# A change to a kernel

A Trainium2 kernel in raw Bass. Each change is traced through the code before it is run; then its result is given, and at the end why.

## The inputs

From the reference program:

~~~python
D_MODEL = 1024
BATCH = 1
SEQ = 256
DEPTH = 1
DEC_BATCH = 1
DEC_SEQ = 1024
PAST_LEN = 512
GRID_W = 64
N_HEADS = 8
N_KV_HEADS = 2
HEAD_DIM = 128
ROPE_THETA = 10000.0
ROT_PAIRS_PER_AXIS = HEAD_DIM // 4
Q_BLOCK = 128
GLA_HEADS = 4
GLA_DK = (D_MODEL // 2) // GLA_HEADS
GLA_DV = D_MODEL // GLA_HEADS
GLA_GATE_RANK = 16
GLA_GATE_NORM = 16.0
GLA_CHUNK = 64
N_EXPERTS = 16
EC_CAPACITY_FACTOR = 2
D_FF_EXPERT = D_MODEL
EPS = 1e-6
ATTN_Q = N_HEADS * HEAD_DIM
ATTN_KV = N_KV_HEADS * HEAD_DIM
GLA_K = GLA_HEADS * GLA_DK
GLA_V = GLA_HEADS * GLA_DV
IN_WIDTHS = (ATTN_Q, ATTN_KV, ATTN_KV, GLA_K, GLA_K, GLA_V, GLA_V, GLA_GATE_RANK, GLA_GATE_RANK, 2 * D_MODEL)
D_IN = sum(IN_WIDTHS)
kernel_name = "hybrid_diffusion_gqa_gla_ec_step"
_drawn_inputs = setup_inputs
def setup_inputs(seed: int = 0) -> dict:
    key = jax.random.key(seed)
    ks = jax.random.split(key, 40)
    nrm = lambda i, shape, s: jax.random.normal(ks[i], shape, jnp.float32) * s
    gain = lambda i, shape: 1.0 + nrm(i, shape, 0.05)
    L = DEPTH
    return {
        "x_prompt": nrm(0, (BATCH, SEQ, D_MODEL), 1.0),
        "x_sample": nrm(1, (DEC_BATCH, DEC_SEQ, D_MODEL), 1.0),
        "cache_k": nrm(2, (DEC_BATCH, L, N_KV_HEADS, PAST_LEN, HEAD_DIM), 1.0),
        "cache_v": nrm(3, (DEC_BATCH, L, N_KV_HEADS, PAST_LEN, HEAD_DIM), 1.0),
        "state_gla_fwd": nrm(4, (DEC_BATCH, L, GLA_HEADS, GLA_DK, GLA_DV), 0.5),
        "state_gla_bwd": nrm(5, (DEC_BATCH, L, GLA_HEADS, GLA_DK, GLA_DV), 0.5),
        "c": nrm(6, (DEC_BATCH, D_MODEL), 1.0),
        "c_ctx": nrm(7, (D_MODEL,), 1.0),
        "g_pre_mix": gain(8, (L, D_MODEL)),
        "g_post_mix": gain(9, (L, D_MODEL)),
        "g_pre_ffn": gain(10, (L, D_MODEL)),
        "g_post_ffn": gain(11, (L, D_MODEL)),
        "w_mod": nrm(12, (L, D_MODEL, 6 * D_MODEL), 0.5 * D_MODEL ** -0.5),
        "b_mod": nrm(13, (L, 6 * D_MODEL), 0.02),
        "w_in": nrm(14, (L, D_MODEL, D_IN), D_MODEL ** -0.5),
        "g_q": gain(15, (L, HEAD_DIM)),
        "g_k": gain(16, (L, HEAD_DIM)),
        "w_gk2_f": nrm(17, (L, GLA_GATE_RANK, GLA_K), GLA_GATE_RANK ** -0.5),
        "b_gk_f": nrm(18, (L, GLA_K), 0.1),
        "w_gk2_b": nrm(19, (L, GLA_GATE_RANK, GLA_K), GLA_GATE_RANK ** -0.5),
        "b_gk_b": nrm(20, (L, GLA_K), 0.1),
        "g_gla": gain(21, (L, GLA_DV)),
        "w_pa": nrm(22, (L, ATTN_Q, D_MODEL), ATTN_Q ** -0.5),
        "w_pg": nrm(23, (L, GLA_V, D_MODEL), GLA_V ** -0.5),
        "w_out": nrm(24, (L, D_MODEL, D_MODEL), D_MODEL ** -0.5),
        "w_router": nrm(25, (L, D_MODEL, N_EXPERTS), D_MODEL ** -0.5),
        "w1": nrm(26, (L, N_EXPERTS, D_MODEL, D_FF_EXPERT), D_MODEL ** -0.5),
        "w3": nrm(27, (L, N_EXPERTS, D_MODEL, D_FF_EXPERT), D_MODEL ** -0.5),
        "w2": nrm(28, (L, N_EXPERTS, D_FF_EXPERT, D_MODEL), D_FF_EXPERT ** -0.5),
    }
def setup_inputs(seed=0):
    import zlib
    import numpy as np
    out = dict(_drawn_inputs(seed))
    spreads = {}
    factors = {'state_gla_fwd': 8.0, 'state_gla_bwd': 4.52, 'g_post_ffn': 4.166, 'g_q': 4.767}
    for name, (base, spread) in spreads.items():
        noise = np.random.default_rng([zlib.crc32(name.encode()), seed]).standard_normal(out[name].shape)
        drawn = base * np.exp(spread * noise) if base else spread * noise
        out[name] = __import__('jax').numpy.asarray(drawn.astype(out[name].dtype))
    for name, factor in factors.items():
        out[name] = (out[name] * factor).astype(out[name].dtype)
    return out
~~~

## The kernel

This version passes the check below. Parts that the changes do not touch are left out, as marked.

~~~python
from contextlib import ExitStack
import concourse.bass as bass
from concourse import mybir
F32 = mybir.dt.float32
F32R = mybir.dt.float32r
U32 = mybir.dt.uint32
I32 = mybir.dt.int32
ALU = mybir.AluOpType
ACT = mybir.ActivationFunctionType
AX = mybir.AxisListType.X
ds = bass.ds
P = 128
D = 1024
KD = D // P
N_CTX, N_LAT, N_PAST = 256, 1024, 512
T_CTX, T_LAT = N_CTX // P, N_LAT // P
NT = T_CTX + T_LAT
N_TOK = N_CTX + N_LAT
HQ, HKV, HD = 8, 2, 128
GQ = HQ // HKV
GH, DK, DV, RANK, CHUNK = 4, 128, 256, 16, 64
GATE_NORM = 16.0
NE = 16
CAP_CTX, CAP_LAT = 2 * N_CTX // NE, 2 * N_LAT // NE
CAP = CAP_CTX + CAP_LAT
EPS = 1e-6
SCALE = float(HD) ** -0.5
GSCALE = float(DK) ** -0.5
BLK = 512
BANK = 512
C_Q, C_K, C_V = 0, 1024, 1280
C_QG, C_KG, C_VG, C_RG = 1536, 2048, 2560, 3584
C_LR = 4608
C_GA, C_GB = 4640, 5664
# ... lines 35 to 38 left out
        self.eng, self.sem, self.n, self.off = eng, sem, 0, None
# ... lines 40 to 51 left out
def build_program(nc, x_prompt, x_sample, cache_k, cache_v, state_gla_fwd, state_gla_bwd, c, c_ctx,
# ... lines 53 to 57 left out
    with ctx:
        sems = {}
        def S(name):
            if name not in sems:
                sems[name] = ctx.enter_context(nc.semaphore(name))
            return sems[name]
        def sb(name, shape, dt=F32):
            return ctx.enter_context(nc.sbuf_tensor(name, shape, dt))
        ps = ctx.enter_context(nc.psum_tensor("ps", [P, 8 * BANK], F32))
# ... lines 67 to 72 left out
        R3, R3r = both("R3", NT * D)
        RW, RWr = both("RW", 2 * KD * BLK)
# ... lines 75 to 84 left out
        gqk = sb("gqk", [P, 2, HD])
# ... lines 86 to 88 left out
        w_lr = sb("w_lr", [P, KD, 2 * RANK])
        wr = sb("wr", [P, KD * NE + P - NE])
        with nc.sbuf_tensor("WK", [P, WORK_N], F32) as WK:
# ... lines 92 to 95 left out
        HALF = N_LAT // 2
        NE2 = 3 * NE
# ... lines 98 to 103 stand in the diff
        Wslot.append(WK[:, 64:64 + KD * BLK].rearrange("p (k n) -> p k n", k=KD))
        def bank(b, n=BANK, parts=P):
            return ps[0:parts, b * BANK:b * BANK + n]
        used = [0]
        def work(n, at=None):
            if at is not None:
                used[0] = at
            o = used[0]
            used[0] += n
            assert used[0] <= WORK_N, used[0]
            return WK[:, o:o + n]
# ... lines 115 to 122 left out
        wmod, win = w_mod[0], w_in[0]
        wpa, wpg, wout = w_pa[0], w_pg[0], w_out[0]
        units = []
# ... lines 126 to 131 left out
        ma_u = len(units)
        for cb in range(2):
# ... lines 134 to 144 stand in the diff
        units += [[(wmod, 5 * D + u * BLK, BLK, 0)] for u in range(2)]
        w_ready, uses, tot = [], [], [0] * 5
# ... lines 147 to 154 left out
        w_full = [S(f"weights_landed_slot{s}") for s in range(5)]
        w_free = [S("weights_used_slot0"), S("weights_used_slot1")]
        def load_unit(sp, u):
            s = slot[u]
            if uses[u] > 0 and s >= 2:
                sp.wait_ge(S("mod_row_kept"), u - 1 if s < 4 else u)
            elif uses[u] > 0:
                sp.wait_ge(w_free[s], uses[u])
# ... lines 163 to 168 stand in the diff
                if e != me:
                    eng.wait_ge(stage_done[e], k)
        def end(eng, me, stages=1):
            eng.drain().then_inc(stage_done[me], stages)
        def gemm(pe, out, lhs, slot, width=BLK, off=0):
            for k in range(KD):
                m = pe.matmul(out, lhs(k), Wslot[slot][:, k, off:off + width], start=(k == 0), stop=(k == KD - 1))
            return m
# ... lines 177 to 182 left out
        vv = work(14 * 256).rearrange("p (b n) -> p b n", b=14)
# ... lines 184 to 191 left out
        def part(u):
            R, o = (R2, 2 * KD * BLK) if u < INTO_Q else (WK, 64 + KD * BLK)
# ... lines 194 to 197 left out
        INTO_Q = PRE + 3
# ... lines 199 to 202 left out
        nrm = [wk_[:, (1 + n) * BLK:(2 + n) * BLK] for n in range(2)]
# ... lines 204 to 218 left out
        def sp_front(sp):
# ... lines 220 to 242 left out
            ):
                sp.dma_start(dst, src, allow_slow_non_contiguous=True).then_inc(S("cache_landed"), 16)
# ... lines 245 to 247 left out
            load_unit(sp, PRE + 1)
            for t in range(T_CTX):
# ... lines 250 to 257 stand in the diff
            load_unit(sp, INTO_Q)
            load_unit(sp, q_u + 1)
# ... lines 260 to 306 left out
                    pe.wait_ge(S("tile_split"), min(n - 1, NT))
# ... lines 308 to 418 left out
                        act.activation(kT[0][:, g, 0:N_PAST], bank(6 + g), ACT.Copy).then_inc(S("tile_high"), 1)
# ... lines 420 to 451 left out
        def dve_front(dve, ch):
# ... lines 453 to 484 left out
                                  kT[0][:, :, cols].bitcast(F32), ALU.subtract).then_inc(S("tile_split"), 1)
# ... lines 486 to 492 left out
            for n, (u, t) in enumerate(qkv_steps):
# ... lines 494 to 507 left out
                if n >= 2:
# ... lines 509 to 515 stand in the diff
                    m = dve.scalar_tensor_tensor(nrm[n % 2][:, h * HD:(h + 1) * HD], src[:, h * HD:(h + 1) * HD], rsq[:, h:h + 1],
                                                 gqk[:, (1 if u == kv_u else 0), :], ALU.mult, ALU.mult)
# ... lines 518 to 542 left out
                        dve.wait_ge(S("tile_high"), g_ + 1)
                        m = dve.tensor_tensor(kT[1][:, g_, 0:N_PAST], bank(6 + g_), kT[0][:, g_, 0:N_PAST].bitcast(F32), ALU.subtract)
                    m.then_inc(S("tile_split"), 1)
# ... lines 546 to 569 left out
            act.activation(qst[g][0], R2[:, o:o + GQ * P] if isinstance(T, int) else R2[:, ds(o, GQ * P)], ACT.Copy).then_inc(S("tile_high"), 1)
        def stage_low(pool, T, g):
            o = T * D + g * GQ * P
            pool.wait_ge(S("tile_high"), T * HKV + (HKV + g + 1))
# ... lines 574 to 677 left out
        def act_attn(act, ch):
# ... lines 679 to 684 left out
            def keep_turned(T, k):
# ... lines 686 to 689 left out
                dst = pT[(k // 2) % 2]
# ... lines 691 to 699 left out
            def keep_out(T, q):
                act.wait_ge(S("values_weighed"), T * GQ + (q + 1))
                o = T * D + q * 2 * P
                dst = R2[:, o:o + 2 * P] if isinstance(T, int) else R2[:, ds(o, 2 * P)]
# ... lines 704 to 723 left out
        mix = R3[:, :].rearrange("p (t n) -> p t n", t=NT)
# ... lines 725 to 734 stand in the diff
            def gate_tile(t, cb):
# ... lines 736 to 738 left out
            def pe_merge(pe, behind=()):
# ... lines 740 to 742 left out
                for m, (v, t) in enumerate(steps_m):
                    pe.wait_ge(S("tile_split"), low0 + m + 1)
# ... lines 745 to 772 left out
                    act.activation(Tsplit[0][:, m % 2, :, :], stationary(m), ACT.Copy).then_inc(S("tile_high"), 1)
# ... lines 774 to 795 left out
                            act.wait_ge(S("tiles_merged"), n0 + NT)
# ... lines 797 to 799 left out
                        act.wait_ge(S("tiles_merged"), n0 + (v // 2) * NT + (t - 2))
# ... lines 801 to 803 left out
            def dve_merge(dve, ch, behind=()):
# ... lines 805 to 809 left out
                    dve.wait_ge(S("tile_high"), high0 + m + 1)
                    dve.tensor_tensor(Tsplit[1][:, m % 2, :, :], stationary(m), Tsplit[0][:, m % 2, :, :].bitcast(F32), ALU.subtract).then_inc(S("tile_split"), 1)
# ... lines 812 to 817 left out
                        dve.tensor_tensor(Wsplit[1][:, k, :], Wslot[slot[u]][:, k, :], Wsplit[0][:, k, :].bitcast(F32), ALU.subtract).then_inc(S("weights_split"), 1)
                tile_low(0)
                weights_low(0)
                for m, (v, t) in enumerate(steps_m):
                    if add and (v, t) == (0, NT - 1):
                        dve.wait_ge(S("gated_out_kept"), GH * NT)
# ... lines 824 to 831 left out
                    if v % 2 == 1:
                        cb = v // 2
                        dve.wait_ge(S("gates_made"), n0 + cb * NT + t + 1)
# ... lines 835 to 840 stand in the diff
                            i = dve.tensor_tensor(dst, dst, gate, ALU.add)
                        else:
                            i = dve.tensor_tensor(dst, gate, bank(m % 4), ALU.mult)
                        i.then_inc(S("tiles_merged"), 1)
# ... lines 845 to 853 left out
        def sp_ma(sp):
            begin(sp, "sp", 4)
            for u in range(ma_u + 1, ma_u + 4):
# ... lines 857 to 862 stand in the diff
        NCH = 3
# ... lines 864 to 879 stand in the diff
        B_ORD = list(range(NT - 1, T_CTX - 1, -1)) + list(range(T_CTX - 1, -1, -1))
        pairs = list(zip(F_ORD, B_ORD))
        NI = len(pairs)
# ... lines 883 to 885 left out
        def slot_of(i, d_):
            return int(pairs[i][d_] > pairs[i][1 - d_])
# ... lines 888 to 890 left out
        FRESH = [i for i in range(NI) if all(t not in pairs[q] for q in range(i) for t in pairs[i])]
        NF = len(FRESH)
        done_in = {t: max(i for i in range(NI) if t in pairs[i]) for t in range(NT)}
        v_order, r_order = [], []
# ... lines 895 to 902 stand in the diff
            return R2[:, h * 2 * N_TOK:(h + 1) * 2 * N_TOK].rearrange("p (a t n) -> p t a n", a=2, t=NT)
        def sp_gla(sp):
            begin(sp, "sp", 5)
            sp.wait_ge(S("gla_cleared"), 1)
            for c_ in range(3):
                o = c_ * 2 * RANK
                sp.dma_start(wg[o:o + RANK, 0, :], w_gk2_f[0]).then_inc(S("gate_weights_landed"), 16)
# ... lines 910 to 929 stand in the diff
            if g:
# ... lines 931 to 934 left out
            m.then_inc(S("gated_out_turned"), 1)
        def square_out(act, h, n):
            t, g = r_order[n], h * NT + n
            act.wait_ge(S("out_kept"), h * NI + done_in[t] + 1)
            if g >= 2:
                act.wait_ge(S("gated_out_turned"), g - 1)
            act.activation(on[n % 2].rearrange("p (a n) -> p a n", a=2), raw_out(h)[:, t, :, :], ACT.Square,
                           accum_out=gst[:, n % 2:n % 2 + 1]).then_inc(S("out_squared"), 1)
        def finish_out(dve, h, n):
            t, g, c = r_order[n], h * NT + n, n % 2
# ... lines 945 to 951 stand in the diff
            for a in range(2):
# ... lines 953 to 957 left out
        def pe_gla(pe):
# ... lines 959 to 969 left out
            def gate(h, n):
                c0, w = CH[n]
                if n:
                    pe.wait_ge(S("log_gates"), h * NCH + n)
                elif h:
                    pe.wait_ge(S("state_moved"), h * 2 * NI)
# ... lines 976 to 978 left out
            def query_key(h, n, a):
                c0, w = CH[n]
                if n == 0 and a == 0:
                    pe.wait_ge(w_full[gla_u % 2], w_ready[gla_u + 2 * h])
                if n == 0 and h:
# ... lines 984 to 989 stand in the diff
                    m = pe.matmul(bank((2 if n == 1 else 0) + a, w), Wslot[gla_u % 2][:, k, a * DK:(a + 1) * DK], hT[:, k, c0:c0 + w],
                                  start=(k == 0), stop=(k == KD - 1))
                m.then_inc(S("q_done") if a == 0 else S("k_done"), 1)
            def values(h, m_):
                t = v_order[m_]
                if m_ < 2:
# ... lines 996 to 1011 stand in the diff
                    pe.wait_ge(S("kd_kept"), h * NI + i)
                for d_ in range(2):
# ... lines 1014 to 1016 left out
            def intra(h, i):
                f = FRESH.index(i)
                if f == 0:
                    pe.wait_ge(S("q_gated"), h * NCH + 3)
# ... lines 1021 to 1027 left out
            def out(h, i):
                if i == 0:
                    pe.wait_ge(S("state_landed"), h * 32 + 32)
                if i in FRESH:
                    pe.wait_ge(S("intra_summed"), h * NF + FRESH.index(i) + 1)
                if h or i:
                    pe.wait_ge(S("out_kept"), h * NI + i)
                pe.wait_ge(S("state_moved"), h * 2 * NI + 2 * i + 1)
                for d_ in range(2):
# ... lines 1037 to 1043 stand in the diff
                        m = pe.matmul(ps[rows, o:o + DV], QE[d_][:, t * P + c_ * CHUNK:t * P + (c_ + 1) * CHUNK], Sst[d_][(2 * i + x) % 3],
                                      start=(i not in FRESH), stop=(x == 1 or i not in FRESH), skip_group_check=True)
# ... lines 1046 to 1052 stand in the diff
                    pe.wait_ge(S("state_moved"), h * 2 * NI + 2 * i)
                for x in range(2):
                    for d_ in range(2):
# ... lines 1056 to 1069 stand in the diff
                gate(h, 1)
                query_key(h, 0, 1)
# ... lines 1072 to 1075 left out
                query_key(h, 1, 1)
                if h:
# ... lines 1078 to 1085 stand in the diff
                    if j in FRESH:
                        intra(h, j)
# ... lines 1088 to 1099 left out
        def act_gla(act, ch):
# ... lines 1101 to 1105 left out
            def softplus(h, n):
                c0, w = CH[n]
# ... lines 1108 to 1113 left out
            def exps(h, n):
                c0, w = CH[n]
# ... lines 1116 to 1126 left out
                act.activation(gA[:, 1, c0:c0 + w], gA[:, 1, c0:c0 + w], ACT.Exp, scale=up).then_inc(S("exps_done"), 1)
            def keep_keys(h, i):
                act.wait_ge(S("kd_turned"), h * NI + i + 1)
                if i >= 2:
                    act.wait_ge(S("chunk_kv"), 2 * (h * NI + i - 1))
# ... lines 1132 to 1157 stand in the diff
                    for n in TAIL:
                        square(h - 1, n)
                exps(h, 0)
                softplus(h, 1)
# ... lines 1162 to 1169 stand in the diff
                    fill(h, j, 0)
                    fill(h, j, 1)
# ... lines 1172 to 1174 left out
        def pool_gla(pool, ch):
# ... lines 1176 to 1180 left out
            for g in range(GH * NT):
                c = g % 2
                pool.wait_ge(S("out_squared"), g + 1)
                if g >= 2:
# ... lines 1185 to 1195 stand in the diff
                cols = slice(c0, c0 + w)
                src = ps[:, 4 * BANK:6 * BANK].rearrange("p (d t) -> p d t", d=2)[:, :, 0:w]
                dve.wait_ge(S("softplus_done"), h * NCH + n + 1)
                m = dve.scalar_tensor_tensor(gB[:, :, cols], src, 0.0, gC[:, :, cols], ALU.min, ALU.subtract)
                m.then_inc(S("log_gates"), 1)
                dve.wait_ge(S("log_gates"), h * NCH + n + 1)
# ... lines 1202 to 1208 left out
            def gated(h, n):
                c0, w = CH[n]
# ... lines 1211 to 1216 left out
                dve.scalar_tensor_tensor(QE[1][:, cols], q, GSCALE, QE[1][:, cols], ALU.mult, ALU.mult).then_inc(S("q_gated"), 1)
# ... lines 1218 to 1220 left out
                dve.tensor_tensor(kDec[1][:, cols], k, kDec[1][:, cols], ALU.mult).then_inc(S("k_gated"), 1)
# ... lines 1222 to 1228 left out
            def states(h, i):
# ... lines 1230 to 1232 left out
                    dve.wait_ge(S("tile_out"), h * NI + i)
                dve.wait_ge(S("chunk_kv"), 2 * (h * NI + i + 1))
                for x in range(2):
                    if i + x >= 1:
                        dve.wait_ge(S("state_moved"), h * 2 * NI + 2 * i + x)
                    for d_ in range(2):
                        s_, c_ = 2 * i + x, chunks_of[d_][x]
                        at = 2 * pairs[i][d_] + c_
# ... lines 1241 to 1248 left out
            def keep_out(h, i):
                dve.wait_ge(S("tile_out"), h * NI + i + 1)
                dst = raw_out(h)[:, tiles_of(i), :, :]
                src = bank(6).rearrange("p (s a n) -> p s a n", s=2, a=2)
                if i not in FRESH:
                    dve.wait_ge(S("out_kept"), h * NI + i)
                    m = dve.tensor_tensor(dst, dst, src, ALU.add)
                else:
                    m = dve.tensor_copy(dst, src)
                m.then_inc(S("out_kept"), 1)
# ... lines 1259 to 1265 stand in the diff
                keep_turned_out(dve, ch, h, n)
            for h in range(GH):
# ... lines 1268 to 1276 left out
                gated(h, 1)
# ... lines 1278 to 1288 stand in the diff
                    if j in r_step:
# ... lines 1290 to 1299 stand in the diff
        pe_mb, act_mb, dve_mb = merge(mb_u, lambda t: ogT[:, :, t * P:(t + 1) * P], 1, 6, True)
        def pe_gla_mb(pe):
            pe.wait_ge(S("intra_masked"), GH * NF)
            pe.wait_ge(S("kd_kept"), GH * NI)
            pe.wait_ge(S("r_used"), GH * NT)
# ... lines 1305 to 1307 left out
        def act_gla_mb(act, ch):
            act.wait_ge(S("tile_out"), GH * NI)
            act.wait_ge(S("state_moved"), GH * 2 * NI)
# ... lines 1311 to 1314 left out
        def dve_gla_mb(dve, ch):
            def first(eng, chain):
# ... lines 1317 to 1327 stand in the diff
                load_unit(sp, u)
        mixT = [[R1r[:, (2 * n + s) * D:(2 * n + s + 1) * D].rearrange("p (k t) -> p k t", k=KD) for n in range(2)] for s in range(2)]
# ... lines 1330 to 1336 stand in the diff
        xh = [work(D) for _ in range(2)]
        sqo = work(D)
# ... lines 1339 to 1529 left out
                dve.tensor_tensor(wo_low[cb][:, k, :], wo_raw[cb][:, k, :], wo_high[cb][:, k, :].bitcast(F32), ALU.subtract).then_inc(S("weights_split"), 1)
# ... lines 1531 to 1746 left out
        xc = R2[:, 0:D].rearrange("p (e k c) -> p e k c", e=GE, k=KD)
        hidf = R2[:, D:2 * D]
# ... lines 1749 to 1756 stand in the diff
            return 2 * ((3 * e + i) % 2) + j
# ... lines 1758 to 1849 left out
                    pe.wait_ge(S("tile_split"), X_LOW + x_split(e))
# ... lines 1851 to 1855 left out
                        pe.wait_ge(S("tile_split"), X_LOW + hid_split(e, q // 2))
# ... lines 1857 to 1919 left out
                act.activation(x_parts[0], xf, ACT.Copy).then_inc(S("tile_high"), 1)
# ... lines 1921 to 1923 left out
                act.activation(hid_parts[0][:, 4 * h:4 * h + 4, :], src, ACT.Copy).then_inc(S("tile_high"), 1)
# ... lines 1925 to 2002 left out
                dve.wait_ge(S("tile_high"), X_HIGH + x_split(e))
                dve.tensor_tensor(x_parts[1], xf, x_parts[0].bitcast(F32), ALU.subtract).then_inc(S("tile_split"), 1)
            def hid_low(e, h):
                dve.wait_ge(S("tile_high"), X_HIGH + hid_split(e, h))
                src = bank(6 + h).rearrange("p (k c) -> p k c", k=4)
                ks = slice(4 * h, 4 * h + 4)
                dve.tensor_tensor(hid_parts[1][:, ks, :], src, hid_parts[0][:, ks, :].bitcast(F32), ALU.subtract).then_inc(S("tile_split"), 1)
# ... lines 2010 to 2053 left out
        def sp_final(sp):
# ... lines 2055 to 2060 left out
            for n, a in enumerate(pairs_f):
                for t in (2 * a, 2 * a + 1):
                    if t not in ADDED:
                        sp.wait_ge(S("y_made0"), 2 * n + t % 2 + 1)
# ... lines 2065 to 2072 stand in the diff
                for t in (2 * a, 2 * a + 1):
                    ch(act.activation(sqf, ff[:, t, :], ACT.Square, accum_out=sf_[:, t:t + 1]))
                act.sem_inc(S("x_sumsq"), 1)
# ... lines 2076 to 2136 left out
    upto, after = i[:, None] <= i[None, :], i[:, None] > i[None, :]
    since, before = i[:, None] >= i[None, :], i[:, None] < i[None, :]
# ... lines 2139 to 2164 left out
~~~

## The check

Each version is built for the chip and then run in the instruction-level simulator with its race detector on. The run must end, and the outputs must be finite and agree with the reference within bounds. A version can fail by a data race, a semaphore race, a deadlock, NaN or inf, wrong values, a read of memory that it has not written, or a refusal by the build. The simulator fills memory that was never written with NaN and refuses most reads of bytes that still belong to an earlier tile. The race detector takes semaphore waits and drains, with what follows from them, as order. Queue order serves between TensorE's matmuls and transposes, except in the row-tile case below; on another engine it does not order a compute instruction's write after an earlier compute instruction's read, whatever the distance. It also counts as data races, when nothing orders them, two engines on one PSUM bank and 32-partition quadrant, reads included; two matmuls from different row tiles of one tiling mode into one bank and quadrant; and two Pool instructions in which different Q7 cores both read or both write the same 16 partitions, the cores being counted from each operand's start partition. A wait on an engine's compute instruction covers its earlier compute instructions. Most reads of SBUF or PSUM bytes last written under another tensor's name are refused, padding included.

## Change 1, to the kernel above

~~~diff
--- before.py
+++ after.py
@@ -98,6 +98,7 @@
         affT = R2[0:NE2, 0:N_CTX + HALF]
         xhat_dram = nc.dram_tensor("xhat_scratch", (N_TOK, D), F32, kind="Internal").ap()
         x1_dram = nc.dram_tensor("x1_scratch", (N_TOK, D), F32, kind="Internal").ap()
+        mix_dram = nc.dram_tensor("mix_scratch", (N_TOK, D), F32, kind="Internal").ap()
         ffn_dram = nc.dram_tensor("ffn_scratch", (N_TOK, D), F32, kind="Internal").ap()
         hT = R1[:, :].rearrange("p (k t) -> p k t", k=KD)
         Wslot = [R[:, s * KD * BLK:(s + 1) * KD * BLK].rearrange("p (k n) -> p k n", k=KD) for R in (RW, R2) for s in range(2)]
@@ -134,11 +135,11 @@
             units += [[(win, C_GA + cb * BLK, BLK, 0)], [(wpa, cb * BLK, BLK, 0)]]
         gla_u = len(units)
         for h in range(GH):
-            units += [[(win, C_QG + h * DK, DK, 0), (win, C_KG + h * DK, DK, DK), (win, C_VG + h * DV, DV, 2 * DK)],
-                      [(win, C_RG + h * DV, DV, 0)]]
+            units += [[(win, C_QG + h * DK, DK, 0), (win, C_KG + h * DK, DK, DK)],
+                      [(win, C_RG + h * DV, DV, 0)] + ([(win, C_VG + (h + 1) * DV, DV, DV)] if h + 1 < GH else [])]
         mb_u = len(units)
         for cb in range(2):
-            units += [[(win, C_GB + cb * BLK, BLK, 0)], [(wpg, cb * BLK, BLK, 0)]]
+            units += [[(win, C_GB + cb * BLK + n * DV, DV, n * DV) for n in range(2)], [(wpg, cb * BLK, BLK, 0)]]
         out_u = len(units)
         units += [[(wout, cb * BLK, BLK, 0)] for cb in range(2)]
         g2_u = len(units)
@@ -163,6 +164,7 @@
             for src, c0, n, o in units[u]:
                 sp.dma_start(Wslot[s][:, :, o:o + n], src[:, c0:c0 + n].rearrange("(k p) n -> p k n", p=P)) \
                     .then_inc(w_full[s], 16)
+        CACHE_ROWS = 16 * 2 * HKV * T_CTX
         stage_done = {e: S("stage_done_" + e) for e in ("pe", "act", "dve", "pool")}
         def begin(eng, me, k):
             for e in ("pe", "act", "dve", "pool"):
@@ -250,8 +252,8 @@
                 sp.wait_ge(S("qk_turned_ready"), t + 1)
                 for g in range(HKV):
                     rows = slice(t * P, (t + 1) * P)
-                    sp.dma_start(new_k[0, 0, g, rows, :], nrm[t % 2][:, g * HD:(g + 1) * HD]).then_inc(S("new_k_stored"), 16)
-                    sp.dma_start(new_v[0, 0, g, rows, :], vv[:, 12 + t, g * HD:(g + 1) * HD]).then_inc(S("new_k_stored"), 16)
+                    sp.dma_start(new_k[0, 0, g, rows, :], nrm[t % 2][:, g * HD:(g + 1) * HD]).then_inc(S("cache_stored"), 16)
+                    sp.dma_start(new_v[0, 0, g, rows, :], vv[:, 12 + t, g * HD:(g + 1) * HD]).then_inc(S("cache_stored"), 16)
             load_unit(sp, q_u)
             load_unit(sp, PRE + 2)
             sp.wait_ge(S("h_kept_act"), NT)
@@ -509,7 +511,7 @@
                     dve.wait_ge(S("qk_turned"), n - 1)
                 if n == T_CTX:
                     dve.wait_ge(S("cache_landed"), N_CACHE)
-                    dve.wait_ge(S("new_k_stored"), 16 * 2 * HKV * T_CTX)
+                    dve.wait_ge(S("cache_stored"), CACHE_ROWS)
                 dve.tensor_scalar(varq[:, 0:H], ssq[:, 0:H], 1.0 / HD, EPS, ALU.mult, ALU.add).then_inc(S("qk_var"), 1)
                 dve.wait_ge(S("qk_rstd"), n + 1)
                 for h in range(H):
@@ -725,10 +727,12 @@
         steps_m = [(v, t) for v in range(4) for t in range(NT)]
         sig_slot = 1 - mb_u % 2
         assert sig_slot == slot[gla_u + 1]
+        JOINTS, HALVES = (GH - 1) * KD, (GH - 1) * 2 * NT
+        HALF_HIGH, HALF_LOW = HKV + HKV * NT + 4 * NT, 1 + NT + 4 * NT
         def merge(u0, branch, tag, k_stage, add):
             n0, m0 = 2 * NT * tag, 4 * NT * tag
-            high0, low0 = HKV + HKV * NT + m0, 1 + NT + m0
-            w0, c0 = 4 * KD * tag, 4 * (KD - 1) * tag
+            high0, low0 = HKV + HKV * NT + m0 + tag * HALVES, 1 + NT + m0 + tag * HALVES
+            w0, c0 = (4 * KD + JOINTS) * tag, 4 * (KD - 1) * tag
             def stationary(m):
                 v, t = steps_m[m]
                 return hT[:, :, t * P:(t + 1) * P] if v % 2 == 0 else branch(t)
@@ -835,6 +839,8 @@
                         dve.wait_ge(S("merge_tile_done"), m0 + m + 1)
                         if add and t >= KD:
                             dve.wait_ge(S("gates_moved"), 2 * cb + t - KD + 1)
+                        if add and (v, t) == (1, 0):
+                            dve.wait_ge(S("mix_moved"), 2 * 16 * NT)
                         dst, gate = mix[:, t, cb * BLK:(cb + 1) * BLK], gate_tile(t, cb)
                         if add:
                             ch(dve.tensor_tensor(gate, gate, bank(m % 4), ALU.mult))
@@ -857,6 +863,9 @@
                 load_unit(sp, u)
             for u in range(gla_u, gla_u + 2):
                 load_unit(sp, u)
+            for t in range(NT):
+                sp.wait_ge(S("tiles_merged"), NT + t + 1)
+                sp.dma_start(mix_dram[t * P:(t + 1) * P, :], mix[:, t, :]).then_inc(S("mix_moved"), 16)
         LR3 = 3 * 2 * RANK
         gkT = R2[0:LR3 + 1, 3 * 2 * N_TOK:3 * 2 * N_TOK + N_TOK]
         wg = R2[0:LR3 + 1, 3 * 2 * N_TOK + N_TOK:3 * 2 * N_TOK + N_TOK + 2 * GH * DK].rearrange("p (r n) -> p r n", r=2)
@@ -864,16 +873,21 @@
         CH = ((T_CTX * P, 512), (T_CTX * P + 512, 512), (0, 256))
         gA, gB, gC = (work(2 * N_TOK, at=n * 2 * N_TOK).rearrange("p (d t) -> p d t", d=2) for n in range(3))
         QE, KE, kDec = (gA[:, 0, :], gB[:, 1, :]), (gB[:, 0, :], gC[:, 1, :]), (gC[:, 0, :], gA[:, 1, :])
-        vg = work(NT * DV, at=6 * N_TOK).rearrange("p (t n) -> p t n", t=NT)
+        vg = [R.rearrange("p (t n) -> p t n", t=NT) for R in (work(NT * DV, at=6 * N_TOK), R3[:, 4 * D:4 * D + NT * DV])]
         sst_blocks = [work(DV) for _ in range(6)]
         Sst = [[sst_blocks[2 * n + d_] for n in range(3)] for d_ in range(2)]
-        rs = [work(DV), work(DV), gqk[:, :, :].rearrange("p a n -> p (a n)"), w_lr[:, :, :].rearrange("p a n -> p (a n)")]
+        qk_slot, rv_slot = gla_u % 2, (gla_u + 1) % 2
+        rs = [Wslot[qk_slot][:, n, DV:2 * DV] for n in range(KD)] + [work(DV), work(DV)]
+        wv_first = R3[:, 6656:6656 + KD * DV].rearrange("p (k n) -> p k n", k=KD)
+        rv_high = R3r[:, 0:KD * BLK].rearrange("p (k n) -> p k n", k=KD)
+        rv_low = RWr[:, rv_slot * KD * BLK:(rv_slot + 1) * KD * BLK].rearrange("p (k n) -> p k n", k=KD)
+        half = [[R3r[:, 6656 + (2 * a + s) * 4 * P:6656 + (2 * a + s + 1) * 4 * P].rearrange("p (k t) -> p k t", k=4) for s in range(2)] for a in range(2)]
         ogT = R2[:, :].rearrange("p (k t) -> p k t", k=KD)
-        spare = Wslot[(gla_u + 1) % 2][:, :, DV:2 * DV]
-        kdT = [spare[:, s, :].rearrange("p (d n) -> p d n", d=2) for s in range(2)]
-        am = spare[:, 2:4, :]
-        amc = [spare[:, 4 + s, :].rearrange("p (s n) -> p s n", s=2) for s in range(2)]
-        on = [spare[:, 6 + s, :] for s in range(2)]
+        kdT = [W.rearrange("p (d n) -> p d n", d=2) for W in (gqk[:, :, :].rearrange("p a n -> p (a n)"), w_lr[:, :, :].rearrange("p a n -> p (a n)"))]
+        tail3 = R3[:, 8704:10240].rearrange("p (s n) -> p s n", s=6)
+        am = tail3[:, 0:2, :]
+        amc = [tail3[:, 2 + s, :].rearrange("p (s n) -> p s n", s=2) for s in range(2)]
+        on = [tail3[:, 4 + s, :] for s in range(2)]
         dec = st[:, 0:4 * NT].rearrange("p (d c) -> p d c", d=2)
         gst = st[:, 52:64]
         F_ORD = list(range(T_CTX, NT)) + list(range(T_CTX))
@@ -895,8 +909,8 @@
         for i in range(NI):
             v_order += [t for t in pairs[i] if t not in v_order]
             r_order += [t for t in pairs[i] if done_in[t] == i]
-        v_step = {0: (2, 3), 1: (4, 5), 2: (6, 7), 3: (8,), 4: (9,)}
-        r_step = {5: (0, 1), 6: (2, 3), 7: (4, 5), 8: (6, 7), 9: (8,), 10: (9,)}
+        v_step = {0: ((2, 3), (4, 5)), 1: ((6, 7), (8, 9))}
+        r_step = {2: (0,), 3: (1,), 4: (2,), 5: (3, 4), 6: (5,), 7: (6,), 8: (7,), 9: (8,), 10: (9,)}
         finished = {i: [n for n, t in enumerate(r_order) if done_in[t] == i] for i in range(NI)}
         TAIL = finished[NI - 1]
         def raw_out(h):
@@ -910,20 +924,26 @@
                 sp.dma_start(wg[o + RANK:o + 2 * RANK, 1, :], w_gk2_b[0]).then_inc(S("gate_weights_landed"), 16)
             sp.dma_start(wg[LR3:LR3 + 1, 0, :], b_gk_f[0:1, :]).then_inc(S("gate_weights_landed"), 16)
             sp.dma_start(wg[LR3:LR3 + 1, 1, :], b_gk_b[0:1, :]).then_inc(S("gate_weights_landed"), 16)
+            sp.wait_ge(S("mix_moved"), 16 * NT)
+            sp.dma_start(wv_first, win[:, C_VG:C_VG + DV].rearrange("(k p) n -> p k n", p=P)).then_inc(S("gate_weights_landed"), 16)
             for h in range(GH):
                 if h:
                     sp.wait_ge(S("tile_out"), h * NI)
-                    sp.wait_ge(S("ctx_state_stored"), 32 * h)
+                    sp.wait_ge(S("cache_stored"), CACHE_ROWS + 32 * h)
                 for d_, src in ((0, state_gla_fwd), (1, state_gla_bwd)):
                     sp.dma_start(Sst[d_][0], src[0, 0, h]).then_inc(S("state_landed"), 16)
                 if h + 1 < GH:
                     for u in (gla_u + 2 * h + 2, gla_u + 2 * h + 3):
                         load_unit(sp, u)
                 else:
-                    load_unit(sp, mb_u)
+                    sp.wait_ge(w_free[qk_slot], uses[mb_u])
+                    for n, (src, c0, w, o) in enumerate(units[mb_u]):
+                        if n == 1:
+                            sp.wait_ge(S("gated_out"), (GH - 1) * NT + KD)
+                        sp.dma_start(Wslot[qk_slot][:, :, o:o + w], src[:, c0:c0 + w].rearrange("(k p) n -> p k n", p=P)).then_inc(w_full[qk_slot], 16)
                 sp.wait_ge(S("state_moved"), (h + 1) * 2 * NI)
                 for d_, dst in ((0, new_sf), (1, new_sb)):
-                    sp.dma_start(dst[0, 0, h], Sst[d_][(2 * NI) % 3]).then_inc(S("ctx_state_stored"), 16)
+                    sp.dma_start(dst[0, 0, h], Sst[d_][(2 * NI) % 3]).then_inc(S("cache_stored"), 16)
         def turn_finished(pe, h, n):
             g = h * NT + n
             pe.wait_ge(S("gated_out"), g + 1)
@@ -945,7 +965,7 @@
             dve.wait_ge(S("out_rstd"), g + 1)
             dve.wait_ge(S("r_used"), g + 1)
             dve.scalar_tensor_tensor(on[c].rearrange("p (a n) -> p a n", a=2), raw_out(h)[:, t, :, :], gst[:, 4 + c:5 + c],
-                                     rs[n % 4].rearrange("p (a n) -> p a n", a=2), ALU.mult, ALU.mult).then_inc(S("gated_out"), 1)
+                                     rs[n].rearrange("p (a n) -> p a n", a=2), ALU.mult, ALU.mult).then_inc(S("gated_out"), 1)
         def keep_turned_out(dve, ch, h, n):
             t, g = r_order[n], h * NT + n
             dve.wait_ge(S("gated_out_turned"), g + 1)
@@ -984,6 +1004,7 @@
                     pe.wait_ge(S("intra_masked") if a == 0 else S("kd_kept"), h * NF if a == 0 else h * NI)
                 if n == 1 and h:
                     pe.wait_ge(S("r_used"), h * NT - 1 + a)
+                    pe.wait_ge(S("v_kept"), NT + h * NT - 1 + a)
                 if n == 2:
                     pe.wait_ge(S("q_gated") if a == 0 else S("k_gated"), h * NCH + 1)
                 for k in range(KD):
@@ -996,16 +1017,39 @@
                     pe.wait_ge(S("q_gated") if m_ == 0 else S("k_gated"), h * NCH + 2)
                 else:
                     pe.wait_ge(S("v_kept"), h * NT + m_ - 1)
-                gemm(pe, bank(2 + m_ % 2, DV), lambda q: hT[:, q, t * P:(t + 1) * P], gla_u % 2, DV, 2 * DK).then_inc(S("v_done"), 1)
+                if m_ == 0:
+                    pe.wait_ge(S("gate_weights_landed"), 16 * 9)
+                for k in range(KD):
+                    m = pe.matmul(bank(2 + m_ % 2, DV), hT[:, k, t * P:(t + 1) * P], wv_first[:, k, :], start=(k == 0), stop=(k == KD - 1))
+                m.then_inc(S("v_done"), 1)
+            def bank_free(h, n):
+                g = h * NT + n
+                if n >= 2:
+                    pe.wait_ge(S("r_used"), g - 1)
+                    if h + 1 < GH:
+                        pe.wait_ge(S("v_kept"), NT + g - 1)
+                elif h:
+                    pe.wait_ge(S("q_gated") if n == 0 else S("k_gated"), h * NCH + 2)
+                else:
+                    pe.wait_ge(S("v_kept"), NT - 1 + n)
             def gates_r(h, n):
                 t = r_order[n]
                 if n == 0:
-                    pe.wait_ge(w_full[(gla_u + 1) % 2], w_ready[gla_u + 2 * h + 1])
-                if n < 2:
-                    pe.wait_ge(S("v_kept"), h * NT + NT - 1 + n)
-                else:
-                    pe.wait_ge(S("r_used"), h * NT + n - 1)
-                gemm(pe, bank(2 + n % 2, DV), lambda q: hT[:, q, t * P:(t + 1) * P], (gla_u + 1) % 2, DV).then_inc(S("r_done"), 1)
+                    pe.wait_ge(w_full[rv_slot], w_ready[gla_u + 2 * h + 1])
+                bank_free(h, n)
+                gemm(pe, bank(2 + n % 2, DV), lambda q: hT[:, q, t * P:(t + 1) * P], rv_slot, DV).then_inc(S("r_done"), 1)
+            def joint(h, n):
+                g = h * NT + n
+                bank_free(h, n)
+                w = (rv_high, rv_low)
+                for s in range(2):
+                    pe.wait_ge(S("tile_split"), HALF_LOW + 2 * g + s + 1)
+                    for k in range(4 * s, 4 * s + 4):
+                        if n == 0:
+                            pe.wait_ge(S("weights_split"), (4 + h) * KD + k + 1)
+                        for z, (a, b) in enumerate(((0, 0), (0, 1), (1, 0))):
+                            m = pe.matmul(bank(2 + n % 2), half[a][s][:, k % 4, :], w[b][:, k, :], start=(k == 0 and z == 0), stop=(k == KD - 1 and z == 2))
+                    m.then_inc(S("r_done"), 1)
             def turn_keys(h, i):
                 pe.wait_ge(S("k_gated"), h * NCH + (3 if i == 0 else max(part_of(t) for t in pairs[i]) + 1))
                 if i:
@@ -1037,7 +1081,10 @@
                     t = pairs[i][d_]
                     o = 6 * BANK + slot_of(i, d_) * DV
                     if i in FRESH:
-                        pe.matmul(ps[:, o:o + DV], amc[FRESH.index(i) % 2][:, d_, :], vg[:, t, :], start=True, stop=False, skip_group_check=True)
+                        pe.matmul(ps[:, o:o + DV], amc[FRESH.index(i) % 2][:, d_, :], vg[h % 2][:, t, :], start=True, stop=False, skip_group_check=True)
+                for d_ in range(2):
+                    t = pairs[i][d_]
+                    o = 6 * BANK + slot_of(i, d_) * DV
                     for x in range(2):
                         c_ = chunks_of[d_][x]
                         rows = slice(c_ * CHUNK, (c_ + 1) * CHUNK)
@@ -1046,7 +1093,7 @@
                 m.then_inc(S("tile_out"), 1)
             def chunk_kv(h, i):
                 pe.wait_ge(S("kd_kept"), h * NI + i + 1)
-                pe.wait_ge(S("v_kept"), h * NT + max(v_order.index(t) for t in pairs[i]) + 1)
+                pe.wait_ge(S("v_kept"), (h + 1) * NT if h else max(v_order.index(t) for t in pairs[i]) + 1)
                 if i == 0:
                     pe.wait_ge(S("log_gates"), h * NCH + 3)
                 else:
@@ -1056,14 +1103,18 @@
                         t, c_ = pairs[i][d_], chunks_of[d_][x]
                         rows = slice(c_ * CHUNK, (c_ + 1) * CHUNK)
                         o = (4 + c_) * BANK + d_ * DV
-                        m = pe.matmul(ps[:, o:o + DV], kdT[i % 2][rows, d_, :], vg[rows, t, :], start=True, stop=True)
+                        m = pe.matmul(ps[:, o:o + DV], kdT[i % 2][rows, d_, :], vg[h % 2][rows, t, :], start=True, stop=True)
                         if x == 1:
                             m.then_inc(S("chunk_kv"), 1)
             def fill(h, j, part):
-                if j in v_step and part < len(v_step[j]):
-                    values(h, v_step[j][part])
+                if h == 0 and j in v_step:
+                    for m_ in v_step[j][part]:
+                        values(h, m_)
                 if j in r_step and part < len(r_step[j]):
-                    gates_r(h, r_step[j][part])
+                    if h + 1 < GH:
+                        joint(h, r_step[j][part])
+                    else:
+                        gates_r(h, r_step[j][part])
             for h in range(GH):
                 gate(h, 0)
                 query_key(h, 0, 0)
@@ -1078,8 +1129,9 @@
                     turn_out(h - 1, TAIL[1])
                 query_key(h, 2, 0)
                 query_key(h, 2, 1)
-                values(h, 0)
-                values(h, 1)
+                if h == 0:
+                    values(h, 0)
+                    values(h, 1)
                 for j in range(NI + 1):
                     if j < NI:
                         turn_keys(h, j)
@@ -1132,26 +1184,54 @@
                 act.activation(kdT[i % 2], ps[:, BANK:BANK + 2 * P].rearrange("p (d n) -> p d n", d=2), ACT.Copy).then_inc(S("kd_kept"), 1)
             def keep_values(h, m_):
                 act.wait_ge(S("v_done"), h * NT + m_ + 1)
-                act.activation(vg[:, v_order[m_], :], bank(2 + m_ % 2, DV), ACT.Copy).then_inc(S("v_kept"), 1)
-                if m_ == NT - 1:
-                    act.sem_inc(w_free[gla_u % 2], 1)
+                act.activation(vg[h][:, v_order[m_], :], bank(2 + m_ % 2, DV), ACT.Copy).then_inc(S("v_kept"), 1)
+            def keep_next_values(h, n):
+                act.wait_ge(S("r_done"), 2 * (h * NT + n + 1))
+                act.activation(vg[(h + 1) % 2][:, r_order[n], :], ps[:, (2 + n % 2) * BANK + DV:(2 + n % 2) * BANK + 2 * DV], ACT.Copy).then_inc(S("v_kept"), 1)
+            def joint_high(h):
+                if h == 0:
+                    act.wait_ge(S("mix_moved"), 16 * NT)
+                act.wait_ge(w_full[rv_slot], w_ready[gla_u + 2 * h + 1])
+                for k in range(KD):
+                    act.activation(rv_high[:, k, :], Wslot[rv_slot][:, k, :], ACT.Copy).then_inc(S("weights_high"), 1)
+            def half_high(h, n):
+                t, g = r_order[n], h * NT + n
+                for s in range(2):
+                    if g:
+                        act.wait_ge(S("r_done"), 2 * (g - 1) + s + 1)
+                    else:
+                        act.wait_ge(S("v_done"), NT)
+                    act.activation(half[0][s], hT[:, 4 * s:4 * s + 4, t * P:(t + 1) * P], ACT.Copy).then_inc(S("tile_high"), 1)
             def swish_gate(h, n):
                 g = h * NT + n
-                act.wait_ge(S("r_done"), g + 1)
-                if g >= 4:
-                    act.wait_ge(S("gated_out"), g - 3)
-                ch(act.activation(rs[n % 4], bank(2 + n % 2, DV), ACT.Exp, scale=-1.0))
-                ch(act.activation(rs[n % 4], rs[n % 4], ACT.Ln, bias=1.0))
-                act.activation(rs[n % 4], rs[n % 4], ACT.Exp, scale=-1.0).then_inc(S("r_gated"), 1)
+                if h + 1 < GH:
+                    act.wait_ge(S("r_done"), 2 * (g + 1))
+                else:
+                    act.wait_ge(S("r_done"), 2 * (GH - 1) * NT + n + 1)
+                if h:
+                    act.wait_ge(S("gated_out"), g - NT + 1)
+                ch(act.activation(rs[n], bank(2 + n % 2, DV), ACT.Exp, scale=-1.0))
+                ch(act.activation(rs[n], rs[n], ACT.Ln, bias=1.0))
+                act.activation(rs[n], rs[n], ACT.Exp, scale=-1.0).then_inc(S("r_gated"), 1)
                 if n == NT - 1:
-                    act.sem_inc(w_free[(gla_u + 1) % 2], 1)
+                    act.sem_inc(w_free[rv_slot], 1)
             def square(h, n):
                 square_out(act, h, n)
             def fill(h, j, part):
-                if j in v_step and part < len(v_step[j]):
-                    keep_values(h, v_step[j][part])
+                if h == 0 and j in v_step:
+                    for m_ in v_step[j][part]:
+                        keep_values(h, m_)
                 if j in r_step and part < len(r_step[j]):
-                    swish_gate(h, r_step[j][part])
+                    n = r_step[j][part]
+                    if h + 1 < GH:
+                        keep_next_values(h, n)
+                    swish_gate(h, n)
+                    if h + 1 < GH and n + 1 < NT:
+                        half_high(h, n + 1)
+                if h + 1 < GH and (j, part) == (0, 1):
+                    joint_high(h)
+                if h + 1 < GH and (j, part) == (1, 1):
+                    half_high(h, 0)
             for h in range(GH):
                 softplus(h, 0)
                 if h:
@@ -1162,8 +1242,9 @@
                 exps(h, 1)
                 softplus(h, 2)
                 exps(h, 2)
-                keep_values(h, 0)
-                keep_values(h, 1)
+                if h == 0:
+                    keep_values(h, 0)
+                    keep_values(h, 1)
                 for j in range(NI + 1):
                     if j < NI:
                         keep_keys(h, j)
@@ -1185,11 +1266,10 @@
                     pool.wait_ge(S("gated_out"), g - 1)
                 ch(pool.tensor_scalar(gst[:, 2 + c:3 + c], gst[:, c:c + 1], 1.0 / DV, EPS, ALU.mult, ALU.add))
                 pool.tensor_tensor(gst[:, 4 + c:5 + c], gst[:, 2 + c:3 + c], mhalf[:, 0:1], ALU.pow).then_inc(S("out_rstd"), 1)
-            pool.wait_ge(S("ctx_state_stored"), 32 * GH)
+            pool.wait_ge(S("cache_stored"), CACHE_ROWS + 32 * GH)
             end(pool, "pool")
         def dve_gla(dve, ch):
             begin(dve, "dve", 5)
-            ch(dve.memset(am, 0.0))
             dve.wait_ge(S("gla_cleared"), 2)
             def sums(h, n):
                 c0, w = CH[n]
@@ -1259,7 +1339,15 @@
             def swish(h, n):
                 g = h * NT + n
                 dve.wait_ge(S("r_gated"), g + 1)
-                dve.tensor_tensor(rs[n % 4], rs[n % 4], bank(2 + n % 2, DV), ALU.mult).then_inc(S("r_used"), 1)
+                dve.tensor_tensor(rs[n], rs[n], bank(2 + n % 2, DV), ALU.mult).then_inc(S("r_used"), 1)
+            def joint_low(h, k):
+                dve.wait_ge(S("weights_high"), (4 + h) * KD + k + 1)
+                dve.tensor_tensor(rv_low[:, k, :], Wslot[rv_slot][:, k, :], rv_high[:, k, :].bitcast(F32), ALU.subtract).then_inc(S("weights_split"), 1)
+            def half_low(h, n):
+                t, g = r_order[n], h * NT + n
+                for s in range(2):
+                    dve.wait_ge(S("tile_high"), HALF_HIGH + 2 * g + s + 1)
+                    dve.tensor_tensor(half[1][s], hT[:, 4 * s:4 * s + 4, t * P:(t + 1) * P], half[0][s].bitcast(F32), ALU.subtract).then_inc(S("tile_split"), 1)
             def finish(h, n):
                 finish_out(dve, h, n)
             def keep_finished(h, n):
@@ -1278,11 +1366,18 @@
                 if h:
                     keep_finished(h - 1, TAIL[1])
                 gated(h, 2)
+                dve.sem_inc(w_free[qk_slot], 1)
+                if h == 0:
+                    dve.wait_ge(S("mix_moved"), 16 * NT)
+                    ch(dve.memset(am, 0.0))
                 for j in range(NI + 1):
                     if j >= 1:
                         states(h, j - 1)
                     if j in FRESH:
                         masked(h, j)
+                    if h + 1 < GH and j < 2:
+                        for k in range(4 * j, 4 * j + 4):
+                            joint_low(h, k)
                     turned = finished.get(j - 3)
                     if turned:
                         keep_finished(h, turned[0])
@@ -1290,10 +1385,16 @@
                         swish(h, r_step[j][0])
                     if j >= 1:
                         keep_out(h, j - 1)
+                    if h + 1 < GH and 1 <= j:
+                        n = r_step[j][0] + 1 if j > 1 else 0
+                        if n < NT:
+                            half_low(h, n)
                     if turned:
                         keep_finished(h, turned[1])
                     if j in r_step and len(r_step[j]) > 1:
                         swish(h, r_step[j][1])
+                        if h + 1 < GH:
+                            half_low(h, r_step[j][1] + 1)
                     for n in finished.get(j - 2, ()):
                         finish(h, n)
             end(dve, "dve")
@@ -1317,11 +1418,15 @@
                 for n in TAIL:
                     finish_out(eng, GH - 1, n)
                 eng.wait_ge(S("gated_out"), GH * NT)
-                eng.wait_ge(S("ctx_state_stored"), 32 * GH)
+                eng.wait_ge(S("cache_stored"), CACHE_ROWS + 32 * GH)
             def keep_last(n):
                 return lambda eng, chain: keep_turned_out(eng, chain, GH - 1, n)
             dve_mb(dve, ch, [first] + [keep_last(n) for n in TAIL])
         def sp_mb(sp):
+            for t in range(NT):
+                if t in (0, KD):
+                    sp.wait_ge(S("tile_out") if t == 0 else S("gated_out_turned"), GH * NI if t == 0 else GH * NT)
+                sp.dma_start(mix[:, t, :], mix_dram[t * P:(t + 1) * P, :]).then_inc(S("mix_moved"), 16)
             for u in (mb_u + 1, mb_u + 2, mb_u + 3, out_u, out_u + 1):
                 if slot[u] == sig_slot:
                     sp.wait_ge(S("tiles_merged"), 4 * NT)
@@ -1330,7 +1435,7 @@
         wo_raw = [Wslot[(out_u + cb) % 2] for cb in range(2)]
         wo_low = [RWr[:, s * KD * BLK:(s + 1) * KD * BLK].rearrange("p (k n) -> p k n", k=KD) for s in ((out_u + cb) % 2 for cb in range(2))]
         wo_high = [R2r[:, 2 * D + cb * KD * BLK:2 * D + (cb + 1) * KD * BLK].rearrange("p (k n) -> p k n", k=KD) for cb in range(2)]
-        WO_SPLIT = 2 * 4 * KD
+        WO_SPLIT = 2 * 4 * KD + JOINTS
         G1b = [work(D, at=0)] + [work(D)]
         xr = [work(D) for _ in range(2)]
         x1b = [work(D) for _ in range(2)]
@@ -1749,8 +1854,8 @@
         ctx_up = carry[:, :]
         yoc = gqk[:, :, :].rearrange("p a n -> p (a n)")
         sct = w_lr[:, :, :].rearrange("p k n -> p (k n)").rearrange("p (m c) -> p m c", m=KD)
-        W_SPLIT, W_USED = 2 * 4 * KD + 2 * KD, 2 * 4 * (KD - 1)
-        X_HIGH, X_LOW = HKV + HKV * NT + 2 * 4 * NT, 1 + NT + 2 * 4 * NT
+        W_SPLIT, W_USED = 2 * 4 * KD + JOINTS + 2 * KD, 2 * 4 * (KD - 1)
+        X_HIGH, X_LOW = HKV + HKV * NT + 2 * 4 * NT + HALVES, 1 + NT + 2 * 4 * NT + HALVES
         def unit_of(e, i, j):
             return 6 * e + 2 * i + j
         def bank_of(e, i, j):
@@ -2065,8 +2170,7 @@
                         sp.dma_start(y_rows(t), ff[:, t, :]).then_inc(S("y_stored"), 16)
             sp.wait_ge(S("y_stored"), 16 * (NT - len(ADDED)))
             sp.wait_ge(S("y_made1"), 16 * len(ADDED) // 2)
-            sp.wait_ge(S("ctx_state_stored"), 32 * GH)
-            sp.wait_ge(S("new_k_stored"), 16 * 2 * HKV * T_CTX)
+            sp.wait_ge(S("cache_stored"), CACHE_ROWS + 32 * GH)
         def act_final(act, ch):
             for n, a in enumerate(pairs_f):
                 act.wait_ge(S(f"rows_landed{a}"), 16 * (landed_before[a] + 2))
~~~

### Trace

1. Hunks in order.
- @98: new DRAM `mix_scratch`.
- @134: the gla even units shrink to two DMAs in columns 0..255, the odd units gain V of head h+1 where h + 1 < GH, and units `mb_u` and `mb_u + 2` become two DMAs each.
- @163, @250, @509: `new_k_stored` becomes `cache_stored`, with `CACHE_ROWS` = 16*2*2*2 = 128.
- @725, @835: offsets `JOINTS` = 24 and `HALVES` = 60, and a `mix_moved` wait in the merge.
- @857: mix is stored to DRAM.
- @864: `vg` gets a second buffer in R3, and `rs`, `rv_high`, `rv_low`, `half`, `kdT`, `am`, `amc`, `on` get new places.
- @895: new `v_step`, `r_step`.
- @910: a ninth DMA on `gate_weights_landed`, and a split load of `mb_u`.
- @945: `rs[n]`. @984, @996: `bank_free`, `joint`, `gates_r`.
- @1037: the loop of `out` is cut in two. @1046, @1056: `vg[h % 2]` and its wait. @1078: `values` only for h = 0.
- @1132 to @1195: ACT copies, high halves, swish, and Pool's wait renamed.
- @1259 to @1290: DVE low halves, `w_free[qk_slot]`, and the `am` memset.
- @1317, @1330, @1749, @2065: mix reload, offsets, renamed waits.

2. R3 layout, 10240 columns. `rv_high` is 0..4095, `vg[1]` 4096..6655, `wv_first` and `half` both 6656..8703, `tail3` 8704..10239. Does `half` overwrite `wv_first` too early? `half_high(0, 0)` executes `act.wait_ge(S("v_done"), NT)`, after PE's last read of `wv_first`. DVE's half follows through `tile_high`. No overlap in time.

3. Can R3 be overwritten before mix is saved? The store of tile t waits `tiles_merged` NT+t+1, which is its second column block. `joint_high(0)` waits `mix_moved` 160 on ACT, DVE waits 160 before `memset(am, 0.0)`, and SP waits 160 before `wv_first`. Later ACT and DVE writes to R3 follow those waits on their own queues. Reload: tiles 0..7 wait `tile_out` 40, tiles 8 and 9 wait `gated_out_turned` 40. The first covers `vg[1]`, the second covers `on`. The DVE merge waits 320 before it first adds into mix.

4. Counters. Pairs are (2,9),(3,8),(4,7),(5,6),(6,5),(7,4),(8,3),(9,2),(0,1),(1,0), so NI = 10, FRESH = 0,1,2,3,8, and NF = 5. `tile_high` gains 2 per tile, for 3*10 tiles = 60 = `HALVES`. `weights_split` gains 3*8 = 24 = `JOINTS`. `r_done` is 2 per joint tile, then one per tile: for h = 3, n = 0 the wait is 61, met by the first `gates_r`. The counts agree.

5. Banks 2 and 3. At n = 2, h = 0, `bank_free` waits `r_used` 1 and `v_kept` 11, which are the swish and V copy of n = 0 in the same bank. At h = 1, n = 0 it waits `q_gated` 5, the second chunk's query in bank 2. `query_key` with n = 1 waits `r_used` 9+a and `v_kept` 19+a. ACT's read comes before DVE's through `r_gated`, so the two do not collide.

6. `rs[0..7]` use columns 256..511 of the query slot. Head loads touch only 0..255. The second piece of `mb_u` waits `gated_out` 38, so n = 0..7 of head 3 have been consumed. `rs[8]` and `rs[9]` sit in the work area. `w_free[qk_slot]` is raised after `gated(h, 2)`, whose inputs are PE's finished queries and keys.

7. Interlock at j = 5, where n = 3 and 4 fall together. `joint(h, 4)` needs `half_low(h, 4)`, which DVE issues after `keep_out(h, 4)`, and that waits for PE's `out(h, 4)`. Whether PE puts `out` between its two fills lies in lines left out; nothing printed shows a cycle.

8. `gate_weights_landed` has eight old DMAs, then `wv_first`, nine in all. `values(0, 0)` waits 144, the full total. The older wait for the gate weights is left out. If it asks for 128, the ninth DMA, not ordered after the first eight, could help meet it; the line is not visible, so this remains only possible.

9. `out`, first trip h = 0, i = 0: pair (2,9), in FRESH. `slot_of` gives d_ = 0 slot 0 (2 > 9 is false) and d_ = 1 slot 1. Both are in bank 6, at columns 0..255 and 256..511. The old order was d_ = 0 intra with `start=True`, its two state products, then d_ = 1 likewise. The new first loop runs `pe.matmul(ps[:, o:o + DV], amc[...][:, d_, :], vg[h % 2][:, t, :], start=True, stop=False, ...)` for d_ = 0 and then d_ = 1, and only afterwards come the state products with `start=(i not in FRESH)`, which is False.

10. Does the second `start=True` hurt slot 0? The Trainium skill's PSUM page says a first matmul of a group clears the written bits over the whole 2 KiB bank for every quadrant written, leaving data, and that a later matmul without the flag overwrites where the bit is clear. Trip d_ = 0 sets the bits of columns 0..255 on all four quadrants. Trip d_ = 1, 128 rows, clears all of bank 6 and sets only 256..511. Then the d_ = 0, x = 0 state product reaches rows of chunk 0, columns 0..255, finds clear bits and overwrites. x = 1 does the same for rows 64..127. The forward intra-chunk sum is gone. Slot 1 accumulates properly.

11. Is this undone elsewhere? `skip_group_check=True` silences the group check. `keep_out` copies bank 6 into `raw_out` for FRESH trips, and later trips only add the other direction. A middle trip i = 3, pair (5,6), has the same pattern. At i = 8, pair (0,1), the loss falls on tile 0. At i = 4 (not FRESH) there is no intra product and each state product starts its own group. So tiles 2, 3, 4, 5 and 0 lose the forward intra term in every head; all bytes stay written and finite.

12. Size. The intra sum covers up to 64 keys per row, including the row's own key, and is comparable with the decayed state term despite the larger initial state. RMS normalization does not restore it. The outputs feed the gated branch, the router and the experts.

13. Weighing. The loss in `out` happens on every schedule, whereas the semaphore doubt of step 8 and the order in step 7 depend on unseen lines. The forecast is a run that ends with finite outputs that differ from the reference by too much.

Verdict before the run: it gives wrong values (chance of passing: 6 in 100).

### Result

The version failed with a semaphore race.

~~~text
SemaphoreRace: PE (I-3362) waits for semaphore $120 gate_weights_landed >= 128, which can be met by SP (I-143) (incremented it to 16), SP (I-144) (incremented it to 32), SP (I-145) (incremented it to 48), SP (I-146) (incremented it to 64), SP (I-147) (incremented it to 80), SP (I-148) (incremented it to 96), SP (I-149) (incremented it to 112), SP (I-150) (incremented it to 128) and also by SP (I-144) (incremented it to 32), SP (I-145) (incremented it to 48), SP (I-146) (incremented it to 64), SP (I-147) (incremented it to 80), SP (I-148) (incremented it to 96), SP (I-149) (incremented it to 112), SP (I-150) (incremented it to 128), SP (I-152) (incremented it to 144): on hardware the wait may pass after either.
~~~

## Trying a fix

Step 8 found this: PE's wait for 128 on `gate_weights_landed` can be met with I-152, the new `wv_first` DMA, standing in for I-143. SP must hold that DMA until 128 is reached. Step 10's cleared PSUM bits are mended too, by restoring `out`'s order.

~~~diff
--- before.py
+++ after.py
@@ -926,4 +926,5 @@
             sp.dma_start(wg[LR3:LR3 + 1, 1, :], b_gk_b[0:1, :]).then_inc(S("gate_weights_landed"), 16)
             sp.wait_ge(S("mix_moved"), 16 * NT)
+            sp.wait_ge(S("gate_weights_landed"), 16 * 8)
             sp.dma_start(wv_first, win[:, C_VG:C_VG + DV].rearrange("(k p) n -> p k n", p=P)).then_inc(S("gate_weights_landed"), 16)
             for h in range(GH):
@@ -1083,7 +1084,4 @@
                     if i in FRESH:
                         pe.matmul(ps[:, o:o + DV], amc[FRESH.index(i) % 2][:, d_, :], vg[h % 2][:, t, :], start=True, stop=False, skip_group_check=True)
-                for d_ in range(2):
-                    t = pairs[i][d_]
-                    o = 6 * BANK + slot_of(i, d_) * DV
                     for x in range(2):
                         c_ = chunks_of[d_][x]
~~~

SP issues the ninth DMA only after the first eight have brought the count to 128, so its increment follows those that PE's wait counts; the total stays 144 and no semaphore is added. In `out`, each direction's state products again follow their own intra product before the next `start=True` clears the bank's bits. The remaining risk is a further fault in the new R3 layout or in an order that rests on left-out lines; the printed counts agree, so passing is likelier than not. Chance of passing: 75 in 100.

The patched version passed the check.

The run confirms that the patched version has no semaphore race, ends, and agrees with the reference; it was not run on a chip. It cures the race: the ninth DMA now follows the full count of 128. What it gives up is any overlap of the `wv_first` load, and of the loads that SP issues after it, with the gate loads. Holding the DMA is not the only cure, although the try says that SP "must" do so: a semaphore of its own for the ninth DMA, if one is free, would also keep its increments out of PE's count. The restored order in `out` was not run alone, so its need is argued from the PSUM rule, not proven by a run.

## Why change 1 failed

For a wait for at least a count, an increment that the wait did not count is safe when it is ordered after the wait or after the increments that the wait counted; before the repair the ninth DMA's was ordered after neither. Before the change the eight gate loads were the whole total, so nothing could substitute. The added wait on `mix_moved` orders the mix stores, not the gate loads.

A chip can be harmed: the Trainium skill's DMA page says completions are not FIFO and that a later DMA's increments can fill an earlier one's count. PE could pass before part of `wg` has landed; no run shows it.

The trace in hindsight. Step 8 found the place but left it "only possible" because the older wait is not printed, and step 13 ranked it below the PSUM loss. The value could be inferred: a gate consumer that needs all eight loads has to wait for their full total. Step 13's forecast of a run that ends with wrong values, and the verdict with it, were false: the failure reported is the semaphore race.

Steps 9 to 12 describe a second fault, and its mechanism follows the PSUM page. The patched version restores the old order there, but no comparison of the outputs with the cut loop in place is printed, so whether that loss alone exceeds the bounds is not shown. Steps 10 and 11 likely name the lost term too narrowly: FRESH names each tile exactly once, and `out` issues no other intra product, so each product likely carries a tile's intra sum of both directions, and that whole sum would be lost for tiles 2, 3, 4, 5 and 0. Step 7's doubt is settled for the patched version, whose run ended.

To carry over. When a DMA is added to a semaphore that already has a full-count wait, recount the old total: an earlier wait for that total is ambiguous unless the new DMA is issued after all the earlier ones have landed, or after that wait has passed.
